# A change to a kernel

A Trainium2 kernel in Tile. Each change is traced through the code before it is run; then its result is given, and at the end why.

## The inputs

From the reference program:

~~~python
D_MODEL = 1024
BATCH = 1
SEQ = 1024
DEPTH = 1
N_META = 16
HEAD_DIM = 64
ATTN_HEADS = (D_MODEL // 2) // HEAD_DIM
KV_HEADS = 2
GQA_GROUP = ATTN_HEADS // KV_HEADS
ATTN_WIDTH = ATTN_HEADS * HEAD_DIM
KV_WIDTH = KV_HEADS * HEAD_DIM
LRU_WIDTH = D_MODEL // 2
LRU_BLOCKS = 8
LRU_BLOCK = LRU_WIDTH // LRU_BLOCKS
LRU_C = 8.0
CONV_WIDTH = 4
WINDOW = 128
BLOCK = 128
PAD = BLOCK - N_META
MIX_WIDTH = ATTN_WIDTH + LRU_WIDTH
IN_WIDTH = ATTN_WIDTH + 2 * KV_WIDTH + 2 * LRU_WIDTH
D_FF = 4 * D_MODEL
EPS = 1e-6
NEG = -1e30
kernel_name = "hymba_griffin_swa_sink_hybrid"
_drawn_inputs = setup_inputs
def setup_inputs(seed: int = 0) -> dict:
    key = jax.random.key(seed)
    ks = jax.random.split(key, 20)
    f32 = jnp.float32
    def nrm(k, shape, scale):
        return jax.random.normal(k, shape, f32) * scale
    u = jax.random.uniform(ks[10], (DEPTH, LRU_WIDTH), f32, 0.9, 0.999)
    a0 = u ** (1.0 / LRU_C)
    lru_lambda = jnp.log(a0) - jnp.log1p(-a0)
    return {
        "x": nrm(ks[0], (BATCH, SEQ, D_MODEL), 1.0),
        "meta_tokens": nrm(ks[1], (N_META, D_MODEL), 1.0),
        "g_pre_mix": 1.0 + nrm(ks[2], (DEPTH, D_MODEL), 0.05),
        "w_in": nrm(ks[3], (DEPTH, D_MODEL, IN_WIDTH), D_MODEL ** -0.5),
        "conv_w": nrm(ks[4], (DEPTH, CONV_WIDTH, LRU_WIDTH), CONV_WIDTH ** -0.5),
        "conv_b": nrm(ks[5], (DEPTH, LRU_WIDTH), 0.01),
        "w_a": nrm(ks[6], (DEPTH, LRU_BLOCKS, LRU_BLOCK, LRU_BLOCK), LRU_BLOCK ** -0.5),
        "b_a": nrm(ks[7], (DEPTH, LRU_WIDTH), 0.01),
        "w_x": nrm(ks[8], (DEPTH, LRU_BLOCKS, LRU_BLOCK, LRU_BLOCK), LRU_BLOCK ** -0.5),
        "b_x": nrm(ks[9], (DEPTH, LRU_WIDTH), 0.01),
        "lru_lambda": lru_lambda,
        "attn_sinks": nrm(ks[11], (DEPTH, ATTN_HEADS), 0.5),
        "w_out": nrm(ks[12], (DEPTH, MIX_WIDTH, D_MODEL), MIX_WIDTH ** -0.5),
        "g_post_mix": 1.0 + nrm(ks[13], (DEPTH, D_MODEL), 0.05),
        "g_pre_ffn": 1.0 + nrm(ks[14], (DEPTH, D_MODEL), 0.05),
        "w_ff1": nrm(ks[15], (DEPTH, D_MODEL, D_FF), D_MODEL ** -0.5),
        "w_ff2": nrm(ks[16], (DEPTH, D_FF, D_MODEL), D_FF ** -0.5),
        "g_post_ffn": 1.0 + nrm(ks[17], (DEPTH, D_MODEL), 0.05),
    }
def setup_inputs(seed=0):
    import zlib
    import numpy as np
    out = dict(_drawn_inputs(seed))
    spreads = {}
    factors = {'b_a': 33.567, 'b_x': 25.66, 'attn_sinks': 8.0}
    for name, (base, spread) in spreads.items():
        noise = np.random.default_rng([zlib.crc32(name.encode()), seed]).standard_normal(out[name].shape)
        drawn = base * np.exp(spread * noise) if base else spread * noise
        out[name] = __import__('jax').numpy.asarray(drawn.astype(out[name].dtype))
    for name, factor in factors.items():
        out[name] = (out[name] * factor).astype(out[name].dtype)
    return out
~~~

## The kernel

This version passes the check below.

~~~python
import math
from contextlib import ExitStack, contextmanager
import concourse.bass as bass
import concourse.tile as tile
from concourse import mybir
from concourse.masks import make_identity
from concourse._compat import with_exitstack
F32 = mybir.dt.float32
F32R = mybir.dt.float32r
AF = mybir.ActivationFunctionType
ALU = mybir.AluOpType
PSUM = bass.MemoryType.PSUM
DRAM = bass.MemoryType.DRAM
P = 128
D = 1024
KC = D // P
T = 1024
NMETA = 16
TT = T + NMETA
HD = 64
NPAIR = 4
NLRU = 4
DFF = 4096
NFF = DFF // P
EPS = 1e-6
NEG = -1e30
FILL_LAG = 1000
Q_COL, K_COL, V_COL, X_COL, Y_COL = 0, 512, 640, 768, 1280
@with_exitstack
def hybrid_layer(
    ctx: ExitStack,
    tc: tile.TileContext,
    x, meta_tokens, g_pre_mix, w_in, conv_w, conv_b, w_a, b_a, w_x, b_x,
    lru_lambda, attn_sinks, w_out, g_post_mix, g_pre_ffn, w_ff1, w_ff2,
    g_post_ffn, out,
):
    nc = tc.nc
    x, out = x[0], out[0]
    w_in, w_out, w_ff1, w_ff2 = w_in[0], w_out[0], w_ff1[0], w_ff2[0]
    const = ctx.enter_context(tc.tile_pool(name="const", bufs=1))
    small = ctx.enter_context(tc.tile_pool(name="small", bufs=4))
    slab = ctx.enter_context(tc.tile_pool(name="slab", bufs=1))
    ps = ctx.enter_context(tc.tile_pool(name="ps", bufs=2, space=PSUM))
    dpool = ctx.enter_context(tc.tile_pool(name="dpool", bufs=1, space=DRAM))
    bufs = {"raw": 2, "ws": 4, "a": 16, "b": 17, "c": 8, "d": 4, "e": 2}
    uid = [0]
    def slot(tag, shape, dt=F32):
        uid[0] += 1
        return slab.tile(shape, dt, tag=tag, name=f"{tag}{uid[0]}", bufs=bufs[tag])
    def pair(tag, shape):
        return slot(tag, shape, F32R), slot(tag, shape, F32R)
    def bank(tag, shape=(P, 512)):
        uid[0] += 1
        return ps.tile(list(shape), F32, tag=tag, name=f"ps_{tag}{uid[0]}")
    def f32(ap):
        return ap.bitcast(F32)
    @contextmanager
    def deferred(n):
        tc.cur_priority += n
        yield
        tc.cur_priority -= n
    last_lut = [None]
    def lut(*args, **kwargs):
        ins = nc.scalar.activation(*args, **kwargs).ins
        if last_lut[0] is not None:
            tc.add_manual_dep(
                ins, last_lut[0],
                mybir.DependencyInfo(
                    mybir.DependencyClass.NoSync, mybir.DependencyReason.DATA
                ),
                reason="lut",
            )
        last_lut[0] = ins.name
    def split(hi, lo, src, eng=None):
        if eng is None:
            nc.scalar.copy(hi, src)
        else:
            eng.tensor_copy(hi, src)
        nc.vector.tensor_tensor(lo, src, f32(hi), op=ALU.subtract)
    def split_scaled(hi, lo, src, scale):
        nc.scalar.activation(hi, src, AF.Copy, scale=scale)
        nc.vector.scalar_tensor_tensor(
            lo, src, scale, f32(hi), op0=ALU.mult, op1=ALU.subtract
        )
    def mm3(dst, lhs, rhs, start, stop):
        (lh, ll), (rh, rl) = lhs, rhs
        nc.tensor.matmul(dst, lh, rh, start=start, stop=False, skip_group_check=True)
        nc.tensor.matmul(dst, lh, rl, start=False, stop=False, skip_group_check=True)
        nc.tensor.matmul(dst, ll, rh, start=False, stop=stop, skip_group_check=True)
    ident = const.tile([P, P], F32, name="ident")
    make_identity(nc, ident)
    meta_t = slot("d", [NMETA, D])
    nc.sync.dma_start(meta_t, meta_tokens)
    xt = []
    def load_x(i):
        t_ = slot("c", [P, D])
        nc.sync.dma_start(t_, x[i * P : (i + 1) * P, :])
        xt.append(t_)
    load_x(0)
    load_x(1)
    g_r = slot("e", [16, P])
    nc.sync.dma_start(g_r[0:8, :], g_pre_mix.rearrange("o (k p) -> (o k) p", p=P))
    nc.sync.dma_start(g_r[8:16, :], g_pre_ffn.rearrange("o (k p) -> (o k) p", p=P))
    gcol = const.tile([P, 16], F32, name="gcol")
    pg = bank("o")
    nc.tensor.transpose(pg[:, :16], g_r, ident[:16, :16])
    nc.vector.tensor_copy(gcol, pg[:, :16])
    g_mix_col, g_ffn_col = gcol[:, 0:8], gcol[:, 8:16]
    half_pow = const.tile([P, 1], F32, name="half_pow")
    nc.gpsimd.memset(half_pow, -0.5)
    def rstd_of(ssq_parts, n=P):
        ms = small.tile([P, 1], F32, name="ms", tag="ms")
        if len(ssq_parts) == 1:
            nc.gpsimd.tensor_scalar(ms[:n], ssq_parts[0], EPS, None, op0=ALU.add)
        else:
            nc.vector.scalar_tensor_tensor(
                ms[:n], ssq_parts[0], EPS, ssq_parts[1], op0=ALU.add, op1=ALU.add
            )
        rs = small.tile([P, 1], F32, name="rs", tag="rs")
        nc.gpsimd.tensor_tensor(rs[:n], ms[:n], half_pow[:n], op=ALU.pow)
        return rs[:n]
    def load_cols(cols, tag="ws"):
        raw = slot("raw", [P, KC, P])
        o = 0
        for c0, n in cols:
            w, lo = c0
            nc.sync.dma_start(
                raw[:, :, o : o + n],
                w[:, lo : lo + n].rearrange("(k p) c -> p k c", p=P),
            )
            o += n
        hi, lo_ = pair(tag, [P, KC, P])
        split(hi, lo_, raw)
        return hi, lo_
    def w_q(j):
        return load_cols(
            [((w_in, Q_COL + HD * j), HD), ((w_in, Q_COL + HD * (j + 4)), HD)]
        )
    def w_x_chunk(c):
        return load_cols([((w_in, X_COL + P * c), P)])
    def w_y_chunk(c):
        return load_cols([((w_in, Y_COL + P * c), P)])
    u = [pair("a", [P, TT]) for _ in range(KC)]
    RMS_SC = 1.0 / math.sqrt(D)
    def norm_rows(src, n):
        xn = slot("d", [P, D])
        ssq = small.tile([P, 1], F32, name="ssq", tag="ssq")
        nc.scalar.activation(xn[:n], src, AF.Square, scale=RMS_SC, accum_out=ssq[:n])
        rs = rstd_of([ssq[:n]], n)
        nc.vector.tensor_scalar(xn[:n], src, rs, None, op0=ALU.mult)
        return xn
    def project(w, pieces, sink):
        wh, wl = w
        for t0, n in pieces:
            acc = bank("acc")
            for kc in range(KC):
                uh, ul = u[kc]
                mm3(
                    acc[:, :n], (wh[:, kc, :], wl[:, kc, :]),
                    (uh[:, t0 : t0 + n], ul[:, t0 : t0 + n]),
                    kc == 0, kc == KC - 1,
                )
            sink(acc[:, :n], t0, n)
    ALL = [(0, 272), (272, 256), (528, 256), (784, 256)]
    REAL2 = [(16, 512), (528, 512)]
    zero = slot("ws", [P, 384])
    nc.vector.memset(zero, 0.0)
    km = const.tile([P, 3, P], F32R, name="km")
    vm = const.tile([P, 2, P], F32R, name="vm")
    nc.vector.tensor_copy(km.rearrange("p a b -> p (a b)"), zero)
    nc.vector.tensor_copy(vm.rearrange("p a b -> p (a b)"), zero[:, :256])
    flip = [0]
    def normed(b):
        rows = [(meta_t, NMETA)] if b == 0 else []
        rows += [(xt[2 * b], P), (xt[2 * b + 1], P)]
        return [(norm_rows(s[:m], m), m) for s, m in rows]
    def transposed(b, xn):
        t0, n = ALL[b]
        for kc in range(KC):
            flip[0] += 1
            pt = bank(("pt", "o", "s")[flip[0] % 3])
            o = 0
            for s, m in xn:
                nc.tensor.transpose(
                    pt[:, o : o + m], s[:m, kc * P : (kc + 1) * P], ident[:m, :m]
                )
                o += m
            uh, ul = u[kc]
            split_scaled(
                uh[:, t0 : t0 + n], ul[:, t0 : t0 + n], pt[:, :n],
                g_mix_col[:, kc : kc + 1],
            )
    def fetch(cols, tag="raw"):
        raw = slot(tag, [P, KC, P])
        o = 0
        for lo, n in cols:
            nc.sync.dma_start(
                raw[:, :, o : o + n],
                w_in[:, lo : lo + n].rearrange("(k p) c -> p k c", p=P),
            )
            o += n
        return raw
    def split_w(raw, tag="ws"):
        hi, lo_ = pair(tag, [P, KC, P])
        split(hi, lo_, raw)
        return hi, lo_
    xn = normed(0)
    rk = fetch([(K_COL, P)])
    rv = fetch([(V_COL, P)])
    rq = fetch([(Q_COL, HD), (Q_COL + 4 * HD, HD)], "e")
    load_x(2)
    load_x(3)
    rx = fetch([(X_COL, P)], "e")
    for i in range(4, 8):
        load_x(i)
    wk = split_w(rk, "b")
    wv = split_w(rv, "b")
    transposed(0, xn)
    wq = split_w(rq)
    wx = split_w(rx)
    nsink = const.tile([P, 8], F32, name="nsink")
    nc.sync.dma_start(nsink, attn_sinks[0].partition_broadcast(P))
    prm_r = slot("d", [8, 512])
    nc.sync.dma_start(prm_r[0:4, :], conv_w[0])
    for i, src in enumerate((conv_b, b_a, b_x, lru_lambda)):
        nc.sync.dma_start(prm_r[4 + i : 5 + i, :], src)
    khh = [slot("b", [P, T], F32R) for _ in range(2)]
    kl = slot("b", [P, T], F32R)
    vk = [slot("b", [P, 8, P], F32R) for _ in range(2)]
    HALF = (slice(0, HD), slice(HD, P))
    vt = slot("c", [P, TT])
    def put_k(hh, lo, src):
        for h in range(2):
            r, o = HALF[h], HALF[1 - h]
            nc.scalar.copy(hh[h][r], src[r])
            nc.vector.tensor_copy(hh[h][o], src[r])
            nc.vector.tensor_tensor(lo[r], src[r], f32(hh[h][r]), op=ALU.subtract)
    def sink_k(acc, t0, n):
        o = 0
        if t0 == 0:
            m = slice(0, NMETA)
            put_k([km[:, 0, m], km[:, 1, m]], km[:, 2, m], acc[:, m])
            o = NMETA
        c = slice(t0 + o - NMETA, t0 - NMETA + n)
        put_k([khh[0][:, c], khh[1][:, c]], kl[:, c], acc[:, o:])
    def sink_v(acc, t0, n):
        nc.scalar.copy(vt[:, t0 : t0 + n], acc)
    def new_q():
        q = pair("b", [P, T])
        def sink_q(acc, t0, n):
            c = slice(t0 - NMETA, t0 - NMETA + n)
            for h in range(2):
                r, o = HALF[h], HALF[1 - h]
                split_scaled(q[h][r, c], q[h][o, c], acc[r], HD ** -0.5)
        return q, sink_q
    def new_x(tag="d"):
        xr = slot(tag, [P, TT])
        def sink_x(acc, t0, n):
            nc.scalar.copy(xr[:, t0 : t0 + n], acc)
        return xr, sink_x
    q0, sink_q0 = new_q()
    xr0, sink_x0 = new_x("c")
    for b in range(4):
        if b:
            transposed(b, normed(b))
        piece = [ALL[b]]
        project(wk, piece, sink_k)
        project(wv, piece, sink_v)
        project(wq, piece if b else [(16, 256)], sink_q0)
        project(wx, piece, sink_x0)
    prm = const.tile([P, NLRU, 8], F32, name="prm")
    pp = bank("o")
    for c in range(NLRU):
        nc.tensor.transpose(
            pp[:, c * 8 : (c + 1) * 8], prm_r[:, c * P : (c + 1) * P], ident[:8, :8]
        )
    nc.vector.tensor_copy(prm.rearrange("p a b -> p (a b)"), pp[:, :32])
    nc.vector.tensor_scalar(nsink, nsink, -1.0, None, op0=ALU.mult)
    mask = const.tile([P, 256], F32, name="mask")
    nc.gpsimd.memset(mask, 0.0)
    nc.gpsimd.affine_select(
        out=mask[:, 0:P], in_=mask[:, 0:P], pattern=[[1, P]], compare_op=ALU.is_gt,
        fill=NEG, base=0, channel_multiplier=-1,
    )
    nc.gpsimd.affine_select(
        out=mask[:, P:256], in_=mask[:, P:256], pattern=[[-1, P]],
        compare_op=ALU.is_ge, fill=NEG, base=0, channel_multiplier=1,
    )
    mask1 = const.tile([P, 256], F32, name="mask1")
    nc.gpsimd.memset(mask1[:, 0:P], NEG)
    nc.gpsimd.memset(mask1[:, 0:NMETA], 0.0)
    nc.gpsimd.affine_select(
        out=mask1[:, 0:NMETA], in_=mask1[:, 0:NMETA], pattern=[[1, NMETA]],
        compare_op=ALU.is_gt, fill=NEG, base=P - NMETA, channel_multiplier=-1,
    )
    nc.gpsimd.tensor_copy(mask1[:, P:256], mask[:, P:256])
    lam = prm[:, :, 7]
    sm = [const.tile([P, NLRU], F32, name=f"sm{i}") for i in range(5)]
    base_e = const.tile([P, NLRU], F32, name="base_e")
    nc.vector.memset(base_e, math.e)
    nabs, ee, sv, s2, acc4 = sm
    nc.vector.scalar_tensor_tensor(nabs, lam, -1.0, lam, op0=ALU.mult, op1=ALU.min)
    nc.gpsimd.tensor_tensor(ee, base_e, nabs, op=ALU.pow)
    nc.vector.tensor_scalar(sv, ee, 2.0, None, op0=ALU.add)
    nc.vector.reciprocal(sv, sv)
    nc.vector.tensor_tensor(sv, sv, ee, op=ALU.mult)
    nc.vector.tensor_tensor(s2, sv, sv, op=ALU.mult)
    nc.vector.tensor_scalar(acc4, s2, 1.0 / 15, 1.0 / 13, op0=ALU.mult, op1=ALU.add)
    for k in (11, 9, 7, 5, 3, 1):
        nc.vector.tensor_tensor(acc4, acc4, s2, op=ALU.mult)
        nc.vector.tensor_scalar(acc4, acc4, 1.0 / k, None, op0=ALU.add)
    nc.vector.tensor_tensor(acc4, acc4, sv, op=ALU.mult)
    nc.vector.tensor_scalar(sv, lam, -1.0, 0.0, op0=ALU.mult, op1=ALU.max)
    nc.vector.scalar_tensor_tensor(sv, acc4, 2.0, sv, op0=ALU.mult, op1=ALU.add)
    m8sp = const.tile([P, NLRU], F32, name="m8sp")
    m4sp = const.tile([P, NLRU], F32, name="m4sp")
    nc.vector.tensor_scalar(m8sp, sv, -8.0, None, op0=ALU.mult)
    nc.vector.tensor_scalar(m4sp, sv, -4.0, None, op0=ALU.mult)
    def put_v(dst, src):
        for h in range(2):
            hi, lo = dst[h][..., HALF[h]], dst[h][..., HALF[1 - h]]
            split(hi, lo, src[..., HALF[h]])
    pv = bank("o")
    nc.tensor.transpose(pv[:NMETA, :P], vt[:, :NMETA], ident)
    put_v([vm[:NMETA, 0, :], vm[:NMETA, 1, :]], pv[:NMETA, :P])
    for b in range(2):
        pv = bank("pt", (P, 4, P))
        for i in range(4):
            o = NMETA + (4 * b + i) * P
            nc.tensor.transpose(pv[:, i, :], vt[:, o : o + P], ident)
        put_v([vk[0][:, 4 * b : 4 * b + 4, :], vk[1][:, 4 * b : 4 * b + 4, :]], pv)
    at = [[None] * 4 for _ in range(2)]
    def at_pair(cp):
        for half in range(2):
            at[half][cp] = pair("b", [P, 2, 512])
    def scores(j, half, q):
        sn = [slot("c", [P, 4, 257]) for _ in range(2)]
        negm = small.tile([P, 2, 4], F32, name="negm", tag="negm")
        den = small.tile([P, 2, 4], F32, name="den", tag="den")
        rden = small.tile([P, 2, 4], F32, name="rden", tag="rden")
        for h in range(2):
            nc.vector.tensor_copy(
                sn[h][:, :, 256], nsink[:, j + 4 * h : j + 4 * h + 1].to_broadcast([P, 4])
            )
        for bp in range(2):
            for h in range(2):
                r = HALF[h]
                sp_ = bank("s", (P, 2, 256))
                def qk(dst, b, hi, lo):
                    c = slice(b * P, (b + 1) * P)
                    nc.tensor.matmul(
                        dst, q[h][:, c], hi, start=True, stop=False,
                        skip_group_check=True,
                    )
                    nc.tensor.matmul(
                        dst, q[h][r, c], lo[r], start=False, stop=True,
                        skip_group_check=True,
                    )
                for i in range(2):
                    b = 4 * half + 2 * bp + i
                    if b == 0:
                        qk(sp_[:, i, 0:P], b, km[:, h, :], km[:, 2, :])
                        qk(sp_[:, i, P:256], b, khh[h][:, 0:P], kl[:, 0:P])
                    else:
                        c = slice((b - 1) * P, (b + 1) * P)
                        qk(sp_[:, i, :], b, khh[h][:, c], kl[:, c])
                for i in range(2):
                    b = 4 * half + 2 * bp + i
                    k = 2 * bp + i
                    nc.vector.tensor_tensor_reduce(
                        out=sn[h][:, k, 0:256], in0=sp_[:, i, :],
                        in1=mask1 if b == 0 else mask, scale=-1.0,
                        scalar=nsink[:, j + 4 * h : j + 4 * h + 1],
                        op0=ALU.add, op1=ALU.min, accum_out=negm[:, h, k : k + 1],
                    )
                    lut(
                        sn[h][:, k, :], sn[h][:, k, :], AF.Exp, scale=-1.0,
                        bias=negm[:, h, k : k + 1], accum_out=den[:, h, k : k + 1],
                    )
        for h in range(2):
            nc.vector.reciprocal(rden[:, h, :], den[:, h, :])
            for k in range(4):
                nc.vector.tensor_scalar(
                    sn[h][:, k, 0:256], sn[h][:, k, 0:256], rden[:, h, k : k + 1],
                    None, op0=ALU.mult,
                )
        return sn
    def attend(j, half, sn):
        flat = [t_.rearrange("p a b -> p (a b)") for t_ in sn]
        for h in range(2):
            ph, pl = pair("c", [P, 1024])
            for bp in range(2):
                pt = bank("pt")
                for i in range(2):
                    for s in range(2):
                        o = (2 * i + s) * P
                        nc.tensor.transpose(
                            pt[:, o : o + P],
                            sn[h][:, 2 * bp + i, s * P : (s + 1) * P], ident,
                        )
                c = slice(512 * bp, 512 * bp + 512)
                split(ph[:, c], pl[:, c], pt)
            po = bank("o")
            def av(kb, oc, n, pc, first, last):
                v = vm[:, h, :] if kb == 0 else vk[h][:, kb - 1, :]
                for k, p_ in enumerate((ph, pl)):
                    nc.tensor.matmul(
                        po[:, oc : oc + n], v, p_[:, pc : pc + n],
                        start=first and k == 0, stop=last and k == 1,
                        skip_group_check=True,
                    )
            kb0 = 4 * half
            av(kb0, 0, P, 0, True, False)
            for i in range(3):
                av(kb0 + 1 + i, i * P, 256, P + 256 * i, False, False)
            av(kb0 + 4, 3 * P, P, 7 * P, False, True)
            r, o = HALF[h], HALF[1 - h]
            part, whole = flat[h][r, 0:512], flat[0][r, 512:1024]
            nc.scalar.copy(part, po[o, :])
            nc.vector.tensor_tensor(whole, po[r, :], part, op=ALU.add)
        ah, al = at[half][j // 2]
        split(ah[:, j % 2, :], al[:, j % 2, :], flat[0][:, 512:1024])
    xc = [None] * NLRU
    def conv(c, xr, tag="d"):
        y = slot(tag, [P, TT])
        nc.vector.tensor_scalar(
            y, xr, prm[:, c, 3:4], prm[:, c, 4:5], op0=ALU.mult, op1=ALU.add
        )
        for k in (2, 1, 0):
            s = 3 - k
            nc.vector.scalar_tensor_tensor(
                y[:, s:], xr[:, : TT - s], prm[:, c, k : k + 1], y[:, s:],
                op0=ALU.mult, op1=ALU.add,
            )
        xc[c] = y
    ys = [None] * NLRU
    def fill_q(j):
        def run(w):
            q, sink = new_q()
            project(w, REAL2, sink)
            qs[j] = q
        return run
    def fill_x(c):
        def run(w):
            xr, sink = new_x()
            project(w, ALL, sink)
            conv(c, xr, "b" if c == 3 else "d")
        return run
    def fill_y(c):
        def run(w):
            y = slot("b" if c == 1 else "d", [P, T])
            def sink(acc, t0, n):
                nc.vector.tensor_copy(y[:, t0 - NMETA : t0 - NMETA + n], acc)
            project(w, REAL2, sink)
            ys[c] = y
        return run
    qs = [q0] + [None] * 3
    conv(0, xr0)
    fills = []
    for kind, j in (("q", 1), ("x", 1), ("q", 2), ("x", 2), ("x", 3), ("q", 3)):
        if kind == "q":
            fills.append((lambda j=j: w_q(j), fill_q(j)))
        else:
            fills.append((lambda j=j: w_x_chunk(j), fill_x(j)))
    for c in range(NLRU):
        fills.append((lambda c=c: w_y_chunk(c), fill_y(c)))
    loaded = [fills[0][0]()]
    def next_fill():
        i = len(loaded) - 1
        if i + 1 < len(fills):
            loaded.append(fills[i + 1][0]())
        else:
            loaded.append(None)
        fills[i][1](loaded[i])
    prev = None
    for j in range(NPAIR):
        for half in range(2):
            if j % 2 == 0 and half == 0:
                at_pair(j // 2)
            sn = scores(j, half, qs[j])
            if True:
                with deferred(FILL_LAG):
                    next_fill()
            if prev is not None:
                attend(*prev)
            prev = (j, half, sn)
    attend(*prev)
    graw = slot("e", [P, 2, NLRU, P])
    nc.gpsimd.memset(graw, 0.0)
    for i, w in enumerate((w_a, w_x)):
        for s in range(2):
            r = slice(HD * s, HD * s + HD)
            nc.sync.dma_start(
                graw[r, i, :, r], w[0, s::2].rearrange("n c d -> c n d")
            )
    gh = slot("e", [P, 2, NLRU, P], F32R)
    gl = slot("b", [P, 2, NLRU, P], F32R)
    split(gh, gl, graw)
    rg = [None] * NLRU
    def gates(c):
        ch, cl = pair("b", [P, TT])
        split(ch, cl, xc[c])
        rg[c] = []
        for i in range(2):
            t_ = slot("c", [P, TT])
            for t0, n in ((0, 348), (348, 348), (696, 344)):
                flip[0] += 1
                acc = bank(("s", "pt", "o")[flip[0] % 3])
                mm3(
                    acc[:, :n], (gh[:, i, c, :], gl[:, i, c, :]),
                    (ch[:, t0 : t0 + n], cl[:, t0 : t0 + n]), True, True,
                )
                lut(
                    t_[:, t0 : t0 + n], acc[:, :n], AF.Sigmoid,
                    bias=prm[:, c, 5 + i : 6 + i],
                )
            rg[c].append(t_)
        nc.vector.tensor_tensor(t_, t_, xc[c], op=ALU.mult)
    av = [None] * NLRU
    def decay(c):
        r = rg[c][0]
        av[c] = slot("b", [P, TT])
        lut(av[c], r, AF.Exp, scale=m8sp[:, c : c + 1])
        lut(r, r, AF.Tanh, scale=m4sp[:, c : c + 1])
    def recur(c):
        r, gi = rg[c]
        lut(r, r, AF.Sqrt, scale=-1.0)
        nc.vector.scalar_tensor_tensor(r, av[c], 1.0, r, op0=ALU.add, op1=ALU.mult)
        nc.vector.tensor_tensor(gi, gi, r, op=ALU.mult)
        nc.vector.tensor_tensor_scan(r, av[c], gi, 0.0, op0=ALU.mult, op1=ALU.add)
    def rec_out(c, half):
        o = 512 * half
        y, h = ys[c][:, o : o + 512], rg[c][0]
        lut(y, y, AF.Gelu_apprx_tanh)
        nc.vector.tensor_tensor(y, y, h[:, NMETA + o : NMETA + o + 512], op=ALU.mult)
        ah, al = at[half][2 + c // 2]
        split(ah[:, c % 2, :], al[:, c % 2, :], y)
    wo_raw = [None] * KC
    def load_wo(kc, tag):
        raw = slot(tag, [P, D])
        if kc < 4:
            nc.sync.dma_start(raw[0:HD, :], w_out[HD * kc : HD * kc + HD, :])
            o = HD * (kc + 4)
            nc.sync.dma_start(raw[HD:P, :], w_out[o : o + HD, :])
        else:
            nc.sync.dma_start(raw, w_out[P * kc : P * kc + P, :])
        wo_raw[kc] = raw
    wo = [None] * KC
    def split_wo(kc, tag, eng=None):
        wo[kc] = pair(tag, [P, D])
        split(wo[kc][0], wo[kc][1], wo_raw[kc], eng)
    for c in range(NLRU):
        gates(c)
    for _ in range(2):
        next_fill()
    for cs in ((0, 1), (2, 3)):
        for c in cs:
            decay(c)
        for c in cs:
            recur(c)
    load_wo(0, "raw")
    load_wo(1, "raw")
    for kc in range(2, 4):
        load_wo(kc, "d")
    split_wo(0, "ws", nc.vector)
    for kc in range(1, 4):
        split_wo(kc, "a")
    for cp in (2, 3):
        at[0][cp] = pair("b", [P, 2, 512])
    for c in range(NLRU):
        rec_out(c, 0)
    for kc in range(4, KC):
        load_wo(kc, ("raw", "d")[kc % 2])
        split_wo(kc, "a")
    for cp in (2, 3):
        at[1][cp] = pair("b", [P, 2, 512])
    for c in range(NLRU):
        rec_out(c, 1)
    gmix_b = slot("e", [P, D])
    nc.scalar.dma_start(gmix_b, g_post_mix[0].partition_broadcast(P))
    gffn_b = slot("e", [P, D])
    nc.scalar.dma_start(gffn_b, g_post_ffn[0].partition_broadcast(P))
    h_dram = dpool.tile([T, D], F32, name="h_dram")
    u2 = [[], []]
    u2_tags = ("c", "b")
    w1 = [None] * NFF
    def load_w1(f):
        w1[f] = load_cols([((w_ff1, P * f), P)])
    def out_mm(t, po, kcs):
        half, o = t // 4, (t % 4) * P
        s = slice(o, o + P)
        for n in range(2):
            c = slice(512 * n, 512 * n + 512)
            for kc in kcs:
                ah, al = at[half][kc // 2]
                mm3(
                    po[n], (ah[:, kc % 2, s], al[:, kc % 2, s]),
                    (wo[kc][0][:, c], wo[kc][1][:, c]), kc == 0, kc == KC - 1,
                )
    def out_banks(t):
        tag = ("pt", "o", "acc", "s")[t if t < 4 else 2 + t % 2]
        return [bank(tag), bank(tag)]
    def out_norm(t, po):
        xr = slot("d", [P, D])
        nc.sync.dma_start(xr, x[t * P : (t + 1) * P, :])
        h = slot("d", [P, D])
        ssq = [small.tile([P, 1], F32, name=f"sq{n}", tag=f"sq{n}") for n in range(2)]
        for n in range(2):
            c = slice(512 * n, 512 * n + 512)
            nc.scalar.activation(
                h[:, c], po[n], AF.Square, scale=RMS_SC, accum_out=ssq[n]
            )
        rs = rstd_of(ssq)
        for n in range(2):
            c = slice(512 * n, 512 * n + 512)
            nc.vector.scalar_tensor_tensor(
                h[:, c], po[n], rs, gmix_b[:, c], op0=ALU.mult, op1=ALU.mult
            )
        nc.vector.tensor_tensor(h, h, xr, op=ALU.add)
        nc.sync.dma_start(h_dram[t * P : (t + 1) * P, :], h)
        ssq2 = small.tile([P, 1], F32, name="ssq", tag="ssq")
        nc.scalar.activation(xr, h, AF.Square, scale=RMS_SC, accum_out=ssq2)
        rs2 = rstd_of([ssq2])
        nc.vector.tensor_scalar(xr, h, rs2, None, op0=ALU.mult)
        return xr
    def u2_tiles(t, xn):
        half = t // 4
        if not u2[half]:
            u2[half] = [pair(u2_tags[half], [P, 2, 512]) for _ in range(KC // 2)]
        o = (t % 4) * P
        for k4 in range(0, KC, 4):
            flip[0] += 1
            pt = bank(("pt", "o")[flip[0] % 2], (P, 4, P))
            for i in range(4):
                kc = k4 + i
                nc.tensor.transpose(pt[:, i, :], xn[:, kc * P : (kc + 1) * P], ident)
            for i in range(4):
                kc = k4 + i
                hh, ll = u2[half][kc // 2]
                split_scaled(
                    hh[:, kc % 2, o : o + P], ll[:, kc % 2, o : o + P], pt[:, i, :],
                    g_ffn_col[:, kc : kc + 1],
                )
    pos = [out_banks(t) for t in range(4)]
    for t in range(4):
        out_mm(t, pos[t], range(4))
    prev = None
    for t in range(8):
        if t == 6:
            load_w1(0)
        if t < 4:
            out_mm(t, pos[t], range(4, KC))
            xn = out_norm(t, pos[t])
        else:
            po = out_banks(t)
            out_mm(t, po, range(KC))
            xn = out_norm(t, po)
        if prev is not None:
            u2_tiles(t - 1, prev)
        prev = xn
    load_w1(1)
    u2_tiles(7, prev)
    ft = [None] * NFF
    w2 = [None] * NFF
    def ffn1(f, half):
        wh, wl = w1[f]
        if ft[f] is None:
            ft[f] = pair("a", [P, T])
        acc = bank("acc")
        for kc in range(KC):
            hh, ll = u2[half][kc // 2]
            mm3(
                acc, (wh[:, kc, :], wl[:, kc, :]), (hh[:, kc % 2, :], ll[:, kc % 2, :]),
                kc == 0, kc == KC - 1,
            )
        rt = slot("d", [P, 2, 512])
        nc.scalar.activation(rt[:, 0, :], acc, AF.Relu)
        nc.vector.tensor_tensor(rt[:, 1, :], rt[:, 0, :], rt[:, 0, :], op=ALU.mult)
        c = slice(512 * half, 512 * half + 512)
        split(ft[f][0][:, c], ft[f][1][:, c], rt[:, 1, :])
    def load_w2(f):
        raw = slot("raw", [P, D])
        nc.sync.dma_start(raw, w_ff2[P * f : P * f + P, :])
        w2[f] = pair("a", [P, D])
        split(w2[f][0], w2[f][1], raw)
    facc = [None] * 8
    def ffn2(group, t, first):
        if first:
            facc[t] = slot("b", [P, D])
        pf = []
        for n in range(2):
            flip[0] += 1
            acc = bank(("pt", "o", "s")[flip[0] % 3])
            c = slice(512 * n, 512 * n + 512)
            s = slice(t * P, (t + 1) * P)
            for i, f in enumerate(group):
                mm3(
                    acc, (ft[f][0][:, s], ft[f][1][:, s]),
                    (w2[f][0][:, c], w2[f][1][:, c]), i == 0, i == len(group) - 1,
                )
            if first:
                nc.scalar.copy(facc[t][:, c], acc)
            else:
                nc.vector.tensor_tensor(facc[t][:, c], acc, facc[t][:, c], op=ALU.add)
            pf.append(acc)
        return pf
    def finish(t, pf):
        h = slot("d", [P, D])
        nc.sync.dma_start(h, h_dram[t * P : (t + 1) * P, :])
        o = slot("d", [P, D])
        acc = facc[t]
        ssq = [small.tile([P, 1], F32, name=f"sq{n}", tag=f"sq{n}") for n in range(2)]
        cols = [slice(512 * n, 512 * n + 512) for n in range(2)]
        for n, c in enumerate(cols):
            nc.scalar.activation(
                pf[n], acc[:, c], AF.Square, scale=RMS_SC, accum_out=ssq[n]
            )
            nc.vector.tensor_tensor(o[:, c], acc[:, c], gffn_b[:, c], op=ALU.mult)
        rs = rstd_of(ssq)
        for c in cols:
            nc.vector.scalar_tensor_tensor(
                o[:, c], o[:, c], rs, h[:, c], op0=ALU.mult, op1=ALU.add
            )
            nc.sync.dma_start(out[t * P : (t + 1) * P, c], o[:, c])
    groups = [[2 * i, 2 * i + 1] for i in range(14)] + [[28, 29, 30, 31]]
    ffn1(0, 0)
    ffn1(1, 0)
    ffn1(0, 1)
    load_w1(2)
    ffn1(1, 1)
    for gi, g in enumerate(groups):
        for f in g:
            load_w2(f)
        if gi + 1 < len(groups):
            nf = groups[gi + 1][0]
            if nf + 1 < NFF:
                load_w1(nf + 1)
            for half in range(2):
                ffn1(nf, half)
        for t in range(8):
            pf = ffn2(g, t, gi == 0)
            if gi == len(groups) - 1:
                finish(t, pf)
        if gi + 1 < len(groups):
            for f in groups[gi + 1][1:]:
                if f + 1 < NFF:
                    load_w1(f + 1)
                for half in range(2):
                    ffn1(f, half)
_INS = ['x', 'meta_tokens', 'g_pre_mix', 'w_in', 'conv_w', 'conv_b', 'w_a', 'b_a', 'w_x',
        'b_x', 'lru_lambda', 'attn_sinks', 'w_out', 'g_post_mix', 'g_pre_ffn', 'w_ff1',
        'w_ff2', 'g_post_ffn']
_OUTS = [((1, 1024, 1024), 'float32')]
def kernel(**inputs):
    import numpy as _np
    import concourse.bacc as _bacc
    import concourse.tile as _tile
    from concourse import mybir as _mybir
    from concourse.bass_utils import run_bass_kernel_spmd as _run
    nc = _bacc.Bacc(
        "TRN2", target_bir_lowering=False, num_devices=1, dynamic_dma_scratch_size=1024
    )
    arrays, args = {}, []
    for name in _INS:
        a = _np.ascontiguousarray(inputs[name])
        arrays[f"in_{name}_dram"] = a
        args.append(nc.dram_tensor(f"in_{name}_dram", a.shape, _mybir.dt.from_np(a.dtype), kind="ExternalInput").ap())
    for i, (shape, dtype) in enumerate(_OUTS):
        dt = _mybir.dt.from_np(_np.dtype(dtype))
        args.append(nc.dram_tensor(f"out_{i}_dram", shape, dt, kind="ExternalOutput").ap())
    with _tile.TileContext(nc, schedule_with_timeline_sim=True) as tc:
        hybrid_layer(tc, *args)
    r = _run(nc, [arrays], core_ids=[0])
    got = tuple(r.results[0][f"out_{i}_dram"] for i in range(len(_OUTS)))
    return got[0]
~~~

## The check

Each version is built for the chip and then run in the instruction-level simulator with its race detector on. The run must end, and the outputs must be finite and agree with the reference within bounds. A version can fail by a data race, a semaphore race, a deadlock, NaN or inf, wrong values, a read of memory that it has not written, or a refusal by the build. The simulator fills memory that was never written with NaN and refuses most reads of bytes that still belong to an earlier tile. Tile gives a tile its slot at its first write; tiles of one tag take their slots in the order in which the code first writes them, while other ready work may be reordered; a deadlock over slots is found when the kernel is built.

## Change 1, to the kernel above

~~~diff
--- before.py
+++ after.py
@@ -578,14 +578,9 @@
         rec_out(c, 1)
     gmix_b = slot("e", [P, D])
     nc.scalar.dma_start(gmix_b, g_post_mix[0].partition_broadcast(P))
-    gffn_b = slot("e", [P, D])
-    nc.scalar.dma_start(gffn_b, g_post_ffn[0].partition_broadcast(P))
     h_dram = dpool.tile([T, D], F32, name="h_dram")
-    u2 = [[], []]
-    u2_tags = ("c", "b")
-    w1 = [None] * NFF
-    def load_w1(f):
-        w1[f] = load_cols([((w_ff1, P * f), P)])
+    t4_dram = dpool.tile([P, 4, 512], F32, name="t4_dram")
+    u2f = [[None] * 4 for _ in range(2)]
     def out_mm(t, po, kcs):
         half, o = t // 4, (t % 4) * P
         s = slice(o, o + P)
@@ -625,8 +620,8 @@
         return xr
     def u2_tiles(t, xn):
         half = t // 4
-        if not u2[half]:
-            u2[half] = [pair(u2_tags[half], [P, 2, 512]) for _ in range(KC // 2)]
+        if u2f[half][0] is None:
+            u2f[half] = [slot("c", [P, 2, 512]) for _ in range(4)]
         o = (t % 4) * P
         for k4 in range(0, KC, 4):
             flip[0] += 1
@@ -636,18 +631,92 @@
                 nc.tensor.transpose(pt[:, i, :], xn[:, kc * P : (kc + 1) * P], ident)
             for i in range(4):
                 kc = k4 + i
-                hh, ll = u2[half][kc // 2]
-                split_scaled(
-                    hh[:, kc % 2, o : o + P], ll[:, kc % 2, o : o + P], pt[:, i, :],
-                    g_ffn_col[:, kc : kc + 1],
-                )
+                dst = u2f[half][kc // 2][:, kc % 2, o : o + P]
+                g = g_ffn_col[:, kc : kc + 1]
+                if i % 2:
+                    nc.vector.tensor_scalar(dst, pt[:, i, :], g, None, op0=ALU.mult)
+                else:
+                    nc.scalar.activation(dst, pt[:, i, :], AF.Copy, scale=g)
+    w1v = w_ff1.rearrange("(b k p) c -> b p k c", b=2, p=P)
+    def w1_load(dst, b, p, a0, a1):
+        c0 = 256 * p
+        nc.sync.dma_start(dst, w1v[b][:, :, c0 + P * a0 : c0 + P * a1])
+    def combine(dst, x0, x1, op):
+        nc.vector.tensor_tensor(dst, x0, x1, op=op)
+    def operand(tiles):
+        pairs = []
+        for t_ in tiles:
+            hi, lo = pair("b", [P, 2, 512])
+            split(hi, lo, t_)
+            pairs.append((hi, lo))
+        return pairs
+    def product(acc, w, op, first):
+        wh, wl = w
+        for kc in range(4):
+            hh, ll = op[kc // 2]
+            mm3(
+                acc, (wh[:, kc, :], wl[:, kc, :]), (hh[:, kc % 2, :], ll[:, kc % 2, :]),
+                first and kc == 0, kc == 3,
+            )
+    LO, HI = slice(0, P), slice(P, 2 * P)
+    r1_tile = [None]
+    def prep_a(p):
+        r0 = slot("raw", [P, 4, 256])
+        w1_load(r0, 0, p, 0, 2)
+        if p % 2 == 0:
+            r1_tile[0] = slot("d", [P, 2, 4, P])
+        s2 = r1_tile[0][:, p % 2]
+        w1_load(s2, 1, p, 1, 2)
+        a11, a21 = r0[:, :, LO], r0[:, :, HI]
+        combine(s2, a21, s2, ALU.add)
+        combine(s2, s2, a11, ALU.subtract)
+        combine(a21, a11, a21, ALU.subtract)
+        hi, lo = pair("ws", [P, 4, 256])
+        split(hi, lo, r0)
+        hl = slot("e", [P, 2, 4, P], F32R)
+        split(hl[:, 0], hl[:, 1], s2)
+        return (
+            (hi[:, :, LO], lo[:, :, LO]), (hl[:, 0], hl[:, 1]),
+            (hi[:, :, HI], lo[:, :, HI]),
+        )
+    def prep_b(p):
+        r0 = slot("raw", [P, 4, 256])
+        w1_load(r0, 0, p, 0, 2)
+        r1 = slot("e", [P, 4, 256])
+        w1_load(r1, 1, p, 0, 2)
+        combine(r1[:, :, LO], r1[:, :, LO], r0[:, :, LO], ALU.add)
+        combine(r1[:, :, HI], r1[:, :, HI], r0[:, :, HI], ALU.add)
+        combine(r1[:, :, LO], r1[:, :, LO], r1[:, :, HI], ALU.subtract)
+        hi, lo = pair("ws", [P, 4, 256])
+        split(hi, lo, r1)
+        return (hi[:, :, HI], lo[:, :, HI]), (hi[:, :, LO], lo[:, :, LO])
+    def prep_c(p):
+        r1 = slot("raw", [P, 4, 256])
+        w1_load(r1, 1, p, 0, 2)
+        hi, lo = pair("ws", [P, 4, 256])
+        split(hi, lo, r1)
+        return (hi[:, :, LO], lo[:, :, LO]), (hi[:, :, HI], lo[:, :, HI])
+    fb = {k: [None] * 8 for k in ("11", "12", "21", "22")}
+    FTAG = {
+        "11": ["d", "b"] * 3 + ["b"] * 2, "12": ["a"] * 8, "21": ["a"] * 8, "22": ["c"] * 8,
+    }
+    def block(k, p):
+        q = p // 2
+        if fb[k][q] is None:
+            fb[k][q] = slot(FTAG[k][q], [P, 2, 512])
+        return fb[k][q][:, p % 2, :]
+    def activate(k, q):
+        t_ = fb[k][q]
+        nc.scalar.activation(t_, t_, AF.Relu)
+        nc.scalar.activation(t_, t_, AF.Square)
     pos = [out_banks(t) for t in range(4)]
     for t in range(4):
         out_mm(t, pos[t], range(4))
     prev = None
+    wa = {}
     for t in range(8):
         if t == 6:
-            load_w1(0)
+            wa[0] = prep_a(0)
         if t < 4:
             out_mm(t, pos[t], range(4, KC))
             xn = out_norm(t, pos[t])
@@ -658,95 +727,166 @@
         if prev is not None:
             u2_tiles(t - 1, prev)
         prev = xn
-    load_w1(1)
+        if t == 5:
+            b11 = operand(u2f[0][0:2])
+    wa[1] = prep_a(1)
+    ya = {}
+    def p1(p):
+        ya[p] = bank(("acc", "s")[p // 2 % 2])
+        product(ya[p], wa[p][0], b11, True)
+        nc.scalar.copy(block("11", p), ya[p])
     u2_tiles(7, prev)
-    ft = [None] * NFF
-    w2 = [None] * NFF
-    def ffn1(f, half):
-        wh, wl = w1[f]
-        if ft[f] is None:
-            ft[f] = pair("a", [P, T])
-        acc = bank("acc")
-        for kc in range(KC):
-            hh, ll = u2[half][kc // 2]
-            mm3(
-                acc, (wh[:, kc, :], wl[:, kc, :]), (hh[:, kc % 2, :], ll[:, kc % 2, :]),
-                kc == 0, kc == KC - 1,
-            )
-        rt = slot("d", [P, 2, 512])
-        nc.scalar.activation(rt[:, 0, :], acc, AF.Relu)
-        nc.vector.tensor_tensor(rt[:, 1, :], rt[:, 0, :], rt[:, 0, :], op=ALU.mult)
-        c = slice(512 * half, 512 * half + 512)
-        split(ft[f][0][:, c], ft[f][1][:, c], rt[:, 1, :])
-    def load_w2(f):
-        raw = slot("raw", [P, D])
-        nc.sync.dma_start(raw, w_ff2[P * f : P * f + P, :])
-        w2[f] = pair("a", [P, D])
-        split(w2[f][0], w2[f][1], raw)
-    facc = [None] * 8
-    def ffn2(group, t, first):
-        if first:
-            facc[t] = slot("b", [P, D])
-        pf = []
-        for n in range(2):
-            flip[0] += 1
-            acc = bank(("pt", "o", "s")[flip[0] % 3])
-            c = slice(512 * n, 512 * n + 512)
-            s = slice(t * P, (t + 1) * P)
-            for i, f in enumerate(group):
-                mm3(
-                    acc, (ft[f][0][:, s], ft[f][1][:, s]),
-                    (w2[f][0][:, c], w2[f][1][:, c]), i == 0, i == len(group) - 1,
-                )
-            if first:
-                nc.scalar.copy(facc[t][:, c], acc)
-            else:
-                nc.vector.tensor_tensor(facc[t][:, c], acc, facc[t][:, c], op=ALU.add)
-            pf.append(acc)
-        return pf
-    def finish(t, pf):
+    p1(0)
+    p1(1)
+    t3 = [slot("a", [P, 2, 512]) for _ in range(2)]
+    t2 = [slot("a", [P, 2, 512]) for _ in range(2)]
+    for i in range(2):
+        combine(t3[i], u2f[1][2 + i], u2f[1][i], ALU.subtract)
+    for i in range(2):
+        combine(t2[i], t3[i], u2f[0][i], ALU.add)
+    ot2 = operand(t2)
+    ot3 = operand(t3)
+    for i in range(2):
+        combine(u2f[1][i], u2f[1][i], u2f[0][i], ALU.subtract)
+        combine(t2[i], u2f[0][2 + i], t2[i], ALU.subtract)
+        nc.sync.dma_start(t4_dram[:, 2 * i : 2 * i + 2, :], t2[i])
+    for p in range(16):
+        if p + 2 < 16:
+            wa[p + 2] = prep_a(p + 2)
+        product(ya[p], wa[p][1], ot2, False)
+        nc.scalar.copy(block("12", p), ya[p])
+        if p + 2 < 16:
+            p1(p + 2)
+        product(ya[p], wa[p][2], ot3, False)
+        nc.scalar.copy(block("21", p), ya[p])
+    wb = {0: prep_b(0)}
+    ot1 = operand(u2f[1][0:2])
+    ob22 = operand(u2f[1][2:4])
+    yb = {}
+    def p5(p):
+        yb[p] = bank(("pt", "o")[p % 2])
+        product(yb[p], wb[p][0], ot1, True)
+        nc.vector.tensor_tensor(block("22", p), yb[p], block("21", p), op=ALU.add)
+    p5(0)
+    for p in range(16):
+        if p + 1 < 16:
+            wb[p + 1] = prep_b(p + 1)
+            p5(p + 1)
+        if p == 15:
+            wc = {0: prep_c(0)}
+        product(yb[p], wb[p][1], ob22, False)
+        nc.vector.tensor_tensor(block("12", p), yb[p], block("12", p), op=ALU.add)
+        if p % 2:
+            activate("22", p // 2)
+            activate("12", p // 2)
+        if p == 2:
+            ob21 = operand(u2f[0][2:4])
+            t4 = [slot("c", [P, 2, 512]) for _ in range(2)]
+            for i in range(2):
+                nc.sync.dma_start(t4[i], t4_dram[:, 2 * i : 2 * i + 2, :])
+    ot4 = operand(t4)
+    w2v = w_ff2.rearrange("(q s a p) (b c) -> q a b p s c", s=2, a=2, p=P, b=2)
+    ADD, SUB = ALU.add, ALU.subtract
+    PLAN = [
+        (("12", "22", ADD), ((0, 0),), (("1", 0, 1.0), ("1", 1, -1.0))),
+        (("12", "11", SUB), ((0, 0), (0, 1), ADD), (("1", 1, 1.0),)),
+        (("11", "22", ADD), ((0, 0), (1, 1), ADD), (("0", 0, 1.0), ("1", 1, 1.0))),
+        (("11",), ((0, 1), (1, 1), SUB), (("0", 1, 1.0), ("1", 1, 1.0))),
+        (("22",), ((1, 0), (0, 0), SUB), (("0", 0, 1.0), ("1", 0, 1.0))),
+        (("11", "21", ADD), ((1, 1),), (("0", 0, -1.0), ("0", 1, 1.0))),
+        (("21", "22", SUB), ((1, 0), (1, 1), ADD), (("0", 0, 1.0),)),
+    ]
+    def prep_2(i, q):
+        fx, wx, _ = PLAN[i]
+        raws = []
+        for n, (a, b) in enumerate(wx[:2]):
+            r = slot(("raw", "e")[n], [P, 2, 512])
+            nc.sync.dma_start(r, w2v[q, a, b])
+            raws.append(r)
+        if len(wx) == 3:
+            combine(raws[0], raws[0], raws[1], wx[2])
+        wh, wl = pair("ws", [P, 2, 512])
+        split(wh, wl, raws[0])
+        if len(fx) == 3:
+            f = slot("b", [P, 2, 512])
+            combine(f, fb[fx[0]][q], fb[fx[1]][q], fx[2])
+        else:
+            f = fb[fx[0]][q]
+        fh, fl = pair("b", [P, 2, 512])
+        split(fh, fl, f)
+        return fh, fl, wh, wl
+    facc = {}
+    steps = [(i, q) for i in range(7) for q in range(8)]
+    ready = {}
+    yc = {}
+    for p in range(16):
+        if p + 1 < 16:
+            wc[p + 1] = prep_c(p + 1)
+        if p == 15:
+            ready[steps[0]] = prep_2(*steps[0])
+        y2 = bank(("acc", "s")[p % 2])
+        product(y2, wc[p][0], ob21, True)
+        nc.vector.tensor_tensor(block("11", p), y2, block("11", p), op=ALU.add)
+        y4 = bank(("pt", "o")[p % 2])
+        product(y4, wc[p][1], ot4, True)
+        nc.vector.tensor_tensor(block("21", p), y4, block("21", p), op=ALU.add)
+        if p % 2:
+            activate("11", p // 2)
+            activate("21", p // 2)
+    def finish(t, gffn_b):
         h = slot("d", [P, D])
         nc.sync.dma_start(h, h_dram[t * P : (t + 1) * P, :])
-        o = slot("d", [P, D])
-        acc = facc[t]
+        o = slot("a", [P, D])
+        acc = facc[str(t // 4), t % 4]
         ssq = [small.tile([P, 1], F32, name=f"sq{n}", tag=f"sq{n}") for n in range(2)]
         cols = [slice(512 * n, 512 * n + 512) for n in range(2)]
         for n, c in enumerate(cols):
             nc.scalar.activation(
-                pf[n], acc[:, c], AF.Square, scale=RMS_SC, accum_out=ssq[n]
-            )
+                o[:, c], acc[:, c], AF.Square, scale=RMS_SC, accum_out=ssq[n]
+            )
+        rs = rstd_of(ssq)
+        for n, c in enumerate(cols):
             nc.vector.tensor_tensor(o[:, c], acc[:, c], gffn_b[:, c], op=ALU.mult)
-        rs = rstd_of(ssq)
-        for c in cols:
             nc.vector.scalar_tensor_tensor(
                 o[:, c], o[:, c], rs, h[:, c], op0=ALU.mult, op1=ALU.add
             )
             nc.sync.dma_start(out[t * P : (t + 1) * P, c], o[:, c])
-    groups = [[2 * i, 2 * i + 1] for i in range(14)] + [[28, 29, 30, 31]]
-    ffn1(0, 0)
-    ffn1(1, 0)
-    ffn1(0, 1)
-    load_w1(2)
-    ffn1(1, 1)
-    for gi, g in enumerate(groups):
-        for f in g:
-            load_w2(f)
-        if gi + 1 < len(groups):
-            nf = groups[gi + 1][0]
-            if nf + 1 < NFF:
-                load_w1(nf + 1)
-            for half in range(2):
-                ffn1(nf, half)
-        for t in range(8):
-            pf = ffn2(g, t, gi == 0)
-            if gi == len(groups) - 1:
-                finish(t, pf)
-        if gi + 1 < len(groups):
-            for f in groups[gi + 1][1:]:
-                if f + 1 < NFF:
-                    load_w1(f + 1)
-                for half in range(2):
-                    ffn1(f, half)
+    written = set()
+    for n, (i, q) in enumerate(steps):
+        if n + 1 < len(steps):
+            ready[steps[n + 1]] = prep_2(*steps[n + 1])
+        fh, fl, wh, wl = ready.pop((i, q))
+        if q == 0:
+            accs = [bank(("acc", "s", "pt", "o")[j]) for j in range(4)]
+        for s_ in range(2):
+            for j in range(4):
+                c = slice(j * P, (j + 1) * P)
+                mm3(
+                    accs[j], (fh[:, s_, c], fl[:, s_, c]), (wh[:, s_, :], wl[:, s_, :]),
+                    q == 0 and s_ == 0, q == 7 and s_ == 1,
+                )
+        if q < 7:
+            continue
+        for j in range(4):
+            for half, b, sign in PLAN[i][2]:
+                if (half, j) not in facc:
+                    facc[half, j] = slot("b" if half == "1" else "a", [P, D])
+                dst = facc[half, j][:, 512 * b : 512 * b + 512]
+                if (half, j, b) not in written:
+                    written.add((half, j, b))
+                    nc.scalar.activation(dst, accs[j], AF.Copy, scale=sign)
+                elif sign > 0:
+                    nc.vector.tensor_tensor(dst, accs[j], dst, op=ALU.add)
+                else:
+                    nc.vector.tensor_tensor(dst, dst, accs[j], op=ALU.subtract)
+        if i == 4:
+            gffn_b = slot("a", [P, D])
+            nc.scalar.dma_start(gffn_b, g_post_ffn[0].partition_broadcast(P))
+            for j in range(4):
+                finish(4 + j, gffn_b)
+        if i == 6:
+            for j in range(4):
+                finish(j, gffn_b)
 _INS = ['x', 'meta_tokens', 'g_pre_mix', 'w_in', 'conv_w', 'conv_b', 'w_a', 'b_a', 'w_x',
         'b_x', 'lru_lambda', 'attn_sinks', 'w_out', 'g_post_mix', 'g_pre_ffn', 'w_ff1',
         'w_ff2', 'g_post_ffn']
~~~

### Trace

1. The hunks in order.
 - gmix/gffn: `gffn_b` leaves tag e; `t4_dram` is added; `u2` becomes `u2f`, F32.
 - `u2_tiles`: four c tiles per half, unsplit, written by ACT and DVE.
 - Helpers `w1_load`, `operand` (b pairs), `product`, `prep_a/b/c` (tags raw, d, ws, e), `fb` with `FTAG` (d, b, a, c), `activate`.
 - t loop: `prep_a(0)` at t = 6, `b11` at t = 5.
 - First FFN product: three loops of 16 over banks acc, s, pt, o.
 - Second product: `PLAN` of seven products by eight q, `prep_2`, `facc` in a and b, `finish` with `o` in a.

2. Is the algebra right? In `prep_a`, `s2` becomes a21+a22-a11 (S2) and `a21` becomes a11-a21 (S3). In `prep_b`, HI is S1 and LO is A12+A11-S1 = S4. `t3` = B22-B12 and `t2` = `t3`+B11. `u2f[1][i]` becomes T1 = B12-B11, and the second `t2` is B21-T2, which is minus T4. Block 12 takes P1+P6, block 21 adds P7, 22 = P5+U3, 12 adds P5+P3, 11 adds P2, and 21 adds A22·(-T4). These are Winograd's sums. `PLAN`, read with F(half, a) = `fb` key (a+1, half+1), is Strassen's seven products. Half 1 is complete after i = 4 and half 0 after i = 6. The formulas hold.

3. PSUM: can `ya[p]` be read and then accumulated on? `first and kc == 0` gives no start flag on later products, and nothing else starts a group in that bank. The Trainium skill (PSUM page) allows a synchronised read in the middle of a group, and a matmul without the flag adds where the bit is set. `ya` alternates acc,acc,s,s, so `p1(4)` in trip 2 takes the slot of `ya[0]`, finished in trip 0. Each add has one PSUM input. This closes.

4. Tag e (2 slots): `gmix_b` and `hl` of `prep_a(0)`; `prep_a(1)` comes after the last `out_norm`, so `gmix_b` is free. Tag d (4): at t = 6 live are xr5, `r1_tile`, xr6, h6, which is four. Later there are `fb["11"]` q = 0, 2, 4 plus one `r1_tile`, again four, and the old `r1_tile` ends at its splits. Both fit.

5. Tag a (16): `wo` (14) ends at `out_mm(7)`. `t3`, `t2` end before the loop's blocks need all 16 slots. Blocks 12 and 21 fill 16. Block 12 is last read by `PLAN` entry 1, so eight slots serve four `facc`, `gffn_b` and rotating `o`. Fits.

6. Tag b (17). Loop A: `b11` 4, `ot2` 4, `ot3` 4, and `fb["11"]` with `["d", "b"] * 3 + ["b"] * 2`, that is q = 1, 3, 5, 6, 7, so 5. The sum is 17, exactly full and workable, because at[1] ended at `out_mm(7)`. In loop B `ot1` 4, `ob22` 4 and the five blocks make 13; at p == 2 `ob21` adds 4, making 17. Full again. `ot4 = operand(t4)` comes after loop B and needs four more; the first of those must come from `ot1` or `ob22`, since `ob21` and `fb["11"]` are needed in loop C.

7. Tag c (8). `u2f[0]` and `u2f[1]` take all eight. `u2f[0][0:2]` end with the T1 combine, `u2f[1]` ends with `ot1` and `ob22`, and `u2f[0][2:4]` end with `ob21` at p == 2. First writes in code order afterwards: `fb["22"][0]` at `p5(0)`, `[1]` at `p5(2)` in trip 1, `t4[0]`, `t4[1]` by DMA in trip 2, `[2]` at `p5(4)` in trip 3, `[3]` at `p5(6)`, `[4]` at `p5(8)`, `[5]` at `p5(10)` in trip 9. That is 2 + 2 + 4 = 8 live. `[6]` is due at `p5(12)` in trip 11. Who gives up a slot?

8. The blocks of 22 live until `prep_2`, after loop C. Only `t4` can leave, and its last reader is `split(hi, lo, t_)` in `ot4`. By step 6 that needs a b slot, so it needs `ot1` read by `p5(15)`, or `ob22` read by the product of p = 15.

9. Question: can the PE run ahead to `p5(15)` while the DVE add of p = 12 waits for its slot? `yb` has two slots in pt and two in o, so banks alone would allow p = 12 to 15 to be in flight. The operands do not. `prep_b` takes `pair("ws", [P, 4, 256])` and ws has 4 slots: the pairs of 12 and 13. The pair of 14 needs that of 12 or that of 13 released; 13's is held in the same way, by the add of p = 13 into the same block 22 q = 6, and the last reader of 12's is `product(yb[12], wb[12][1], ob22, False)`. That product writes `yb[12]`, which `nc.vector.tensor_tensor(block("22", p), yb[p], ...)` must read first. That add is the instruction waiting for the c slot. So `p5(14)` cannot start, nor `p5(15)`.

10. The cycle closes: block 22 q = 6 waits for `t4`; `t4` waits for `ot4`; `ot4` waits for `ot1`/`ob22`; those wait for `p5(15)`, which waits for the ws pair of 12, which waits for the add into block 22 q = 6. Reordering other ready work does not break it, since within c, b and ws first writes follow the code's order and no tile outside the cycle can be released.

11. Remaining places, briefly. `prep_2` holds at most f, fh, fl for two steps beside five blocks and four `facc` in b, which fits. Beside `fb["11"]`, `finish` uses the one spare d slot in turn. Tile sizes are at most 4096 bytes a partition, under the tags' existing maxima, so space does not grow. The `t4_dram` write and read are both seen by Tile's dependency tracking. No GpSimd operand touches PSUM in the new lines, and every new tile is written before it is read.

12. Weighing: sums, banks and operands hold, but tag c needs ten tiles where eight slots exist, and the two that could leave are tied to a full tag b. This does not depend on timing. The forecast is that the build finds a slot deadlock in loop B, at the first write of `fb["22"][6]`.

Verdict before the run: it deadlocks (chance of passing: 4 in 100).

### Result

The version deadlocked.

~~~text
DeadlockException: Deadlock detected!
Tile d1064_7444 (needed by I-7445, InstDMACopy from kernel.py::838) is waiting for a slot of tag 'd' of pool 'slab' (bufs=4); all of that tag's slots are held by d1062_7427, d471_3715, d506_3912, d534_4132.
Tile b690_5267 (needed by I-5269, InstTensorCopy from kernel.py::76) is waiting for a slot of tag 'b' of pool 'slab' (bufs=17); all of that tag's slots are held by b492_3802, b520_4022, b548_4242, b562_4352, b576_4462, b589_4596, b590_4597, b591_4600, b592_4601, b593_4604, b594_4605, b595_4608, b596_4609, b615_4746, b616_4747, b617_4750, b618_4751.
Tile c670_5106 (needed by I-5107, InstTensorTensor from kernel.py::769) is waiting for a slot of tag 'c' of pool 'slab' (bufs=8); all of that tag's slots are held by c598_4625, c609_4689, c619_4754, c620_4755, c626_4782, c637_4863, c648_4944, c659_5025.
Tile e824_6115 (needed by I-6116, InstDMACopy from kernel.py::804) is waiting for a slot of tag 'e' of pool 'slab' (bufs=2); all of that tag's slots are held by e677_5165, e683_5208.
Tile ws678_5170 (needed by I-5172, InstTensorCopy from kernel.py::76) is waiting for a slot of tag 'ws' of pool 'slab' (bufs=4); all of that tag's slots are held by ws667_5089, ws668_5090, ws673_5132, ws674_5133.
Tile raw699_5309 (needed by I-5310, InstDMACopy from kernel.py::643) is waiting for a slot of tag 'raw' of pool 'slab' (bufs=2); all of that tag's slots are held by raw687_5244, raw694_5275.
If the tiles on a line above must be live at the same time, raise bufs= for their tag or give some of them another tag.
  line 911, in kernel: with _tile.TileContext(nc, schedule_with_timeline_sim=True) as tc:
~~~

## Trying a fix

Steps 8 to 10 found it: `c670_5106` is `fb["22"][6]`, `c619_4754` and `c620_4755` are `t4`, `b690_5267` opens `ot4`, `ws678_5170` is `prep_b(14)`'s pair. The d, e and raw lines follow from that stall. `t4` must leave c.

~~~diff
--- before.py
+++ after.py
@@ -782,7 +782,7 @@
         if p == 2:
             ob21 = operand(u2f[0][2:4])
-            t4 = [slot("c", [P, 2, 512]) for _ in range(2)]
-            for i in range(2):
-                nc.sync.dma_start(t4[i], t4_dram[:, 2 * i : 2 * i + 2, :])
+    t4 = [slot("e", [P, 2, 512]) for _ in range(2)]
+    for i in range(2):
+        nc.sync.dma_start(t4[i], t4_dram[:, 2 * i : 2 * i + 2, :])
     ot4 = operand(t4)
     w2v = w_ff2.rearrange("(q s a p) (b c) -> q a b p s c", s=2, a=2, p=P, b=2)
~~~

Tag c then holds just the eight blocks of 22, in slots the `u2f` tiles give up. `t4` takes both e slots after `prep_b(15)`'s split; e is next needed in `prep_2` for `PLAN` entry 1. `ot4` gets its b slots from `ot1` after `p5(15)`, which no longer waits for it. Loop C holds 13 b tiles, 16 with the first `prep_2`. The unprinted bounds on the combined sums are the main remaining risk. Chance of passing: 88 in 100.

The patched version passed the check.

The pass confirms that loading `t4` into tag e after loop B breaks the cycle, and that the sums hold within the check's bounds; the patched version was not run on a chip. It cures the fault for the check. It gives up the load of `t4` placed at `p == 2`. "`t4` must leave c" says more than was tested: the message also names raising `bufs=`, which was not tried.

## Why change 1 failed

By the check's text, tiles of one tag take slots in the code's order, each at its first write; a held slot comes back only after its tile's last use. Before the change, c last took the four pairs of `u2[0]`, exactly eight tiles, and no later tile took a slot of c, so no first write in c waited for those tiles to end.

On a chip. The build stops while the instructions are being ordered, so no program exists and nothing reaches a chip.

The trace in hindsight. The trace's forecast was right. Steps 6 to 10 decided it: b full at 17 in loop B, ten tiles for eight c slots, and the ws pair of 12 that closes the ring. The result settles the question in step 9, whether the PE could run ahead to `p5(15)`: `prep_b(14)` stood blocked. The patched version keeps the sums of step 2 and the open PSUM groups of step 3, so those held in the simulator.

To carry over. When a change holds a tile in a tag for a later consumer, count that tag's live tiles at each first write up to that consumer. Where the slots run out, follow everything the consumer waits for, its own slots included, and see whether any of it depends on the first write that is waiting in the first tag.
